# A change to a kernel

A Trainium2 kernel in raw Bass. Each change is traced through the code before it is run; then its result is given, and at the end why.

## The inputs

From the reference program:

~~~python
D_MODEL = 1024
BATCH = 1
SEQ = 512
DEPTH = 2
GRID_W = 64
CTX_LEN = 256
N_AB = (DEPTH + 1) // 2
N_C = DEPTH // 2
A_HEADS = 8
A_KV_HEADS = 2
A_HEAD_DIM = 64
A_WIDTH = A_HEADS * A_HEAD_DIM
A_KV_WIDTH = A_KV_HEADS * A_HEAD_DIM
WINDOW = 128
Q_BLOCK = WINDOW
ROPE_BASE = 10000.0
B_WIDTH = D_MODEL // 2
CONV_W = 3
AB_IN_WIDTH = 2 * A_WIDTH + 2 * A_KV_WIDTH + 4 * B_WIDTH
AB_OUT_WIDTH = A_WIDTH + B_WIDTH
C_HEADS = 8
C_KEY_DIM = 128
C_VAL_DIM = D_MODEL // C_HEADS
C_F_WIDTH = C_HEADS * C_KEY_DIM
C_I_WIDTH = C_HEADS * C_VAL_DIM
C_IN_WIDTH = 3 * C_F_WIDTH + 2 * C_I_WIDTH
CHUNK = 32
DEEPNORM_ALPHA = (2 * DEPTH) ** 0.25
DEEPNORM_BETA = (8 * DEPTH) ** -0.25
LN_EPS = 1e-5
RMS_EPS = 1e-6
HEAD_DIM = 64
N_ATTN_HEADS = 8
N_KV_GROUPS = 2
GQA_RATIO = N_ATTN_HEADS // N_KV_GROUPS
ATTN_WIDTH = N_ATTN_HEADS * HEAD_DIM
N_MLP_GROUPS = 8
MLP_WIDTH = N_MLP_GROUPS * HEAD_DIM
MIX_WIDTH = ATTN_WIDTH + MLP_WIDTH
KV_WIDTH = N_KV_GROUPS * HEAD_DIM
N_BRANCH = 3
def setup_inputs(seed=0):
    out = dict(first_inputs(seed))
    for name, value in second_inputs(seed + 1).items():
        if name != "x":
            out[name + "_2"] = value
    return out
def setup_inputs(seed=0):
    import zlib
    import numpy as np
    out = dict(_drawn_inputs(seed))
    spreads = {}
    factors = {'ctx': 4.593,
     'sink_ab': 64.0,
     'gnorm_c': 8.0,
     'cmp_b1_2': 3.194,
     'gmlp_ln_g_2': 4.847,
     'gmlp_ln_b_2': 24.143,
     'conv_b_2': 2.672,
     'ple_norm_g_2': 7.341,
     'cmp_b2_2': 2.941}
    for name, (base, spread) in spreads.items():
        noise = np.random.default_rng([zlib.crc32(name.encode()), seed]).standard_normal(out[name].shape)
        drawn = base * np.exp(spread * noise) if base else spread * noise
        out[name] = __import__('jax').numpy.asarray(drawn.astype(out[name].dtype))
    for name, factor in factors.items():
        out[name] = (out[name] * factor).astype(out[name].dtype)
    return out
~~~

## The kernel

This version passes the check below. Parts that the changes do not touch are left out, as marked.

~~~python
import numpy as np
from contextlib import ExitStack
import concourse.bass as bass
from concourse import mybir
P = 128
D = 1024
L = 512
LC = 256
T = L + LC
KT = D // P
HD = 64
NH = 8
NT4 = 4
# ... lines 14 to 17 left out
FT = FF // P
# ... lines 19 to 25 stand in the diff
LN_EPS = 1e-5
RMS_EPS = 1e-6
NEG = -1e30
ASCALE = HD ** -0.5
KSCALE = P ** -0.5
SEG_ADA = [("ada0", 12), ("ada1", 12)]
# ... lines 32 to 35 left out
    at, out = 0, {}
# ... lines 37 to 40 left out
U0, NU0 = first_units(SEG_ADA)
U1, NU1 = first_units(SEG_AB)
UC, NUC = first_units(SEG_C)
# ... lines 44 to 47 left out
    at, out = 0, {}
# ... lines 49 to 52 left out
V1, NV1 = columns([("c", 8), ("cc", 8), ("b_ada0", 24), ("b_ada1", 24), ("ln_g0", 8), ("ln_b0", 8), ("ln_g1", 8),
                   ("ln_b1", 8), ("conv", 12), ("gnorm", 1)])
# ... lines 55 to 57 left out
CF, NCF = columns([("ident", P), ("ones", P), ("r1", P), ("r2", P), ("reset", L), ("one", LC), ("eps", 2)])
CG, NCG = columns([("tri", P), ("cos2", L), ("sin2", L), ("cosc", 64), ("sinc", 64), ("fold", 64)])
CA, NCA = columns([("cos1", L), ("sin1", L)])
CB, NCB = columns([("ident", P), ("up", P), ("low", P), ("cmp", NB * 32), ("scan", 2 * 8 * P)])
class Sems:
    def __init__(self, nc, es, tag):
        def sem(name):
            return es.enter_context(nc.semaphore(f"{name}_{tag}"))
        self.load = sem("load")
        self.load2 = sem("load2")
        self.store = sem("store")
        self.act_step = sem("act_step")
        self.dve_step = sem("dve_step")
        self.pe_tile = sem("pe_tile")
        self.act_out = sem("act_out")
        self.dve_out = sem("dve_out")
# ... lines 74 to 76 left out
        self.normed = sem("normed")
        self.flipped = sem("flipped")
        self.used = sem("used")
        self.copied = sem("copied")
        self.mixed = sem("mixed")
        self.squares = sem("squares")
        self.sums = sem("sums")
        self.ready = sem("ready")
# ... lines 85 to 93 left out
        self.summed = sem("summed")
# ... lines 95 to 108 left out
        self.res_scaled = sem("res_scaled")
        self.res_next = sem("res_next")
        self.rms_root = sem("rms_root")
# ... lines 112 to 119 stand in the diff
        self.turned = sem("turned")
        self.layer_var = sem("layer_var")
        self.layer_root = sem("layer_root")
        self.operand = sem("operand")
# ... lines 124 to 126 left out
        self.kept = sem("kept")
# ... lines 128 to 134 stand in the diff
    O = mybir.AluOpType
    AX = mybir.AxisListType.X
    es = ExitStack()
    with es:
# ... lines 139 to 141 left out
        cf = sb("cf", NCF)
        cb = sb("cb", NCB, bf16)
        v1 = sb("v1", NV1)
        mod = sb("mod", 2 * 48)
        cond = sb("cond", 32)
        psb = es.enter_context(nc.psum_tensor("ps", [P, 8 * 512], f32))
        X = xb_[:, :].rearrange("p (k t) -> p k t", k=KT)
        PS = psb[:, :].rearrange("p (b n) -> p b n", b=8)
# ... lines 150 to 157 left out
        def modv(l, part, who, j):
            c = l * 48 + (part * 8 + j) * 2 + who
            return mod[:, c:c + 1]
        ident, ones = const("ident"), const("ones")
        class Carve:
            def __init__(self, at, memory):
                self.at, self.memory = at, memory
            def __call__(self, n):
# ... lines 166 to 168 left out
                return self.memory[:, a:a + n]
        sets = [Sems(nc, es, "a"), Sems(nc, es, "b")]
# ... lines 171 to 200 stand in the diff
                self.arrived, self.hi, self.split = arrived, hi, split
            def raw(self, n):
                return self.raws[n % RAW]
            def high(self, n):
                return self.highs[n % SLOTS]
            def low(self, n):
# ... lines 207 to 216 stand in the diff
                    self.fetch(sp, src, n)
            def split_high(self, act, n, free=None):
                act.wait_ge(self.arrived[n % RAW], 16 * (n // RAW + 1))
                if free:
                    act.wait_ge(*free)
                nc.scalar.activation(self.high(n), self.raw(n), A.Copy).then_inc(self.hi, 1)
            def split_low(self, eng, n, by_pool=False):
                eng.wait_ge(self.hi, n + 1)
                (nc.gpsimd if by_pool else nc.vector).tensor_tensor(self.low(n), self.raw(n), self.high(n).bitcast(f32), O.subtract)\
                    .then_inc(self.split, 1)
# ... lines 227 to 232 left out
        class SplitTiles:
            def __init__(self, S, src, high, low):
# ... lines 235 to 359 stand in the diff
        x_high, x_low = shsb("x_high", KT * T, f32r), shsb("x_low", KT * T, f32r)
        xh = [x_high[:, k * T:(k + 1) * T] for k in range(KT)]
        xl = [x_low[:, k * T:(k + 1) * T] for k in range(KT)]
# ... lines 363 to 369 left out
        def absb(name, cols, dt=f32):
            return ab.enter_context(nc.sbuf_tensor(name, [P, cols], dt))
        ab_raw, ab_high, ab_low = absb("ab_raw", UNIT), absb("ab_high", UNIT, f32r), absb("ab_low", UNIT, f32r)
        ab_stream = SplitStream([place_raw[:, :], ab_raw[:, :]], [place_high[:, :], ab_high[:, :]],
                                [place_low[:, :], ab_low[:, :]], w_arrived[0:2], w_hi, w_split)
        arena1 = absb("arena1", 19300)
# ... lines 376 to 379 left out
        yin_at = c.at
        yin = c(KT * T).rearrange("p (j t) -> p j t", j=KT)
        ca = c(NCA)
        esink = c(16)
        nsink = esink[:, 0:8]
        ab_mark = c.at
        UP = T + 4
# ... lines 387 to 400 stand in the diff
                     + [("xb", j) for j in range(1, 4)] + [("cg", j) for j in range(4)]
# ... lines 402 to 413 left out
            with nc.Block() as block:
# ... lines 415 to 427 stand in the diff
                        if i >= 4:
                            old = tiles[i - 4]
                            pe.wait_ge(S.dve_out if old[0] in by_dve else S.act_out, count(old))
# ... lines 431 to 441 left out
                        if t[0] == "v":
                            for m in range(6):
                                ts = slice(m * P, (m + 1) * P)
                                for k in range(KT):
                                    last = product3(ps[:, ts], xh[k][:, ts], xl[k][:, ts], wh[:, k, :], wl[:, k, :],
                                                    k == 0, k == KT - 1)
# ... lines 448 to 462 stand in the diff
                            u = n // 2 + 1
                            ab_stream.split_high(act, u0 + u, (S.pe_tile, unit_done[u - SLOTS]) if u >= SLOTS else None)
# ... lines 465 to 472 left out
                def _(dve):
                    steps = [0]
                    def link(ins):
                        steps[0] += 1
                        ins.then_inc(S.dve_step, 1)
                        dve.wait_ge(S.dve_step, steps[0])
# ... lines 479 to 499 left out
                    def rotate(j):
# ... lines 501 to 503 left out
                            .then_inc(S.dve_out, 1)
# ... lines 505 to 516 stand in the diff
                                link(nc.vector.memset(upad, 0.0))
                        elif kind == "cg":
# ... lines 519 to 521 left out
        def stage_ab_attention():
# ... lines 523 to 534 left out
            for n in range(NQ):
                loc = list(range(max(0, n - 1), min(NB - 1, n + 1) + 1)) if n < NB else []
                for rp in range(2):
                    G = 2 * n + rp
# ... lines 539 to 559 left out
            with nc.Block() as block:
                @block.sync
                def _(sp):
                    sp.sem_clear(N.range)
# ... lines 564 to 628 left out
                def _(act):
# ... lines 630 to 646 left out
                    def copy(u):
                        G, part, cs, ks = units[u]
                        w = len(cs) * len(ks) * P
                        if u >= 2:
# ... lines 651 to 653 left out
                            else:
                                act.wait_ge(S.used, middles)
                        for g in range(2):
# ... lines 657 to 662 stand in the diff
                            if s in last_of:
# ... lines 664 to 669 stand in the diff
                    def link(ins):
                        steps[0] += 1
                        ins.then_inc(S.dve_step, 1)
                        dve.wait_ge(S.dve_step, steps[0])
# ... lines 674 to 725 left out
                    for s in range(NU_ + LAG + 1):
# ... lines 727 to 734 left out
                        if s > LAG:
# ... lines 736 to 742 stand in the diff
            sq, total = c(KT * L).rearrange("p (k t) -> p k t", k=KT), c(L)
            assert c.at <= yin_at
            c = Carve(ab_mark, arena1)
            ring = [c(UNIT) for _ in range(3)]
# ... lines 747 to 757 left out
            with nc.Block() as block:
                @block.sync
                def _(sp):
                    def unit(u):
                        if u >= 3:
                            sp.wait_ge(S.used, u - 2)
                        sp.dma_start(ring[u % 3], d["w1"][U0["ada1"] + u]).then_inc(w_arrived[2 + u % 3], 16)
# ... lines 765 to 787 left out
                def _(pool):
                    done = [0]
                    def add(out, a, b):
# ... lines 791 to 793 left out
                        nc.gpsimd.tensor_tensor(out, a, b, O.add).then_inc(S.pooled, 1)
                    def gather(who, k):
                        out = total[:, 0:(L, LC)[who]]
# ... lines 797 to 806 stand in the diff
                        pool.wait_ge(S.squares, k + 2)
                        add(sq[:, k, :], sq[:, k, :], sq[:, k + 1, :])
                    pool.wait_ge(S.sums, 1)
# ... lines 810 to 820 stand in the diff
                    for k in range(0, KT, 2):
                        low(1, k)
                @block.tensor
                def _(pe):
                    def tile(i):
                        u, cols, ts = u0 + i // 2, slice((i % 2) * P, (i % 2 + 1) * P), spans[i // KT]
                        if i >= 4:
                            pe.wait_ge(S.dve_out, i - 3)
# ... lines 829 to 839 stand in the diff
                        if u == 0:
                            pe.wait_ge(S.act_step, 1)
# ... lines 842 to 849 left out
                    def flip(b):
                        pe.wait_ge(S.act_out, b + 1)
                        if b == 4:
                            pe.wait_ge(S.ready, 2)
                        for j in range(4):
                            last = nc.tensor.matmul(PS[:, 7, 8 * b + 2 * j:8 * b + 2 * j + 2],
# ... lines 856 to 875 stand in the diff
# ... lines 876 to 892 left out
                def _(act):
# ... lines 894 to 900 left out
                    def squares(who):
                        if who:
                            act.wait_ge(S.sums, 2)
                        for k in range(KT):
                            act.wait_ge(S.layer_var, KT * who + k + 1)
                            nc.scalar.activation(sq[:, k, 0:(L, LC)[who]], X[:, k, spans[who]], A.Square)\
                                .then_inc(S.squares, 1)
                    def root(who):
# ... lines 909 to 916 stand in the diff
                    act.wait_ge(S.ready, 1)
                    nc.scalar.activation(cond_[:, :, 0:2], v1[:, 0:16].rearrange("p (w k) -> p k w", w=2), A.Silu)\
                        .then_inc(S.act_step, 1)
# ... lines 920 to 929 left out
                    split(u0 + 6)
# ... lines 931 to 944 stand in the diff
                    turn(4)
# ... lines 946 to 953 stand in the diff
                    steps = [0]
                    def link(ins):
                        steps[0] += 1
                        ins.then_inc(S.dve_step, 1)
                        dve.wait_ge(S.dve_step, steps[0])
# ... lines 959 to 964 left out
                    def low(n):
                        ab_stream.split_low(dve, n)
# ... lines 967 to 1017 left out
                    for k in range(KT):
# ... lines 1019 to 1040 stand in the diff
        def stage_out1():
            S, N = stage_sems()
            u0 = UC["c_out"]
            yt = [v[:, 0:L] for v in xh], [v[:, 0:L] for v in xl]
            tiles_in = SplitTiles(S, [yh[:, k, :] for k in range(KT)], *yt)
            with nc.Block() as block:
                @block.sync
# ... lines 1048 to 1056 stand in the diff
                        nc.scalar.activation(X[:, k, 0:L], X[:, k, 0:L], A.Identity, bias=vec1("ln_b0", k),
                                             scale=vec1("ln_g0", k)).then_inc(S.res_scaled, 1)
# ... lines 1059 to 1087 left out
        def stage_layer_norm(l, W, sq, tmp, start=None):
# ... lines 1089 to 1092 left out
            with nc.Block() as block:
                @block.sync
                def _(sp):
                    sp.sem_clear(N.range)
                    if start:
                        sp.wait_ge(S.load, start(sp, S))
# ... lines 1099 to 1124 left out
                def _(dve):
# ... lines 1126 to 1132 left out
                    dve.wait_ge(S.dve_step, 1)
                    dve.wait_ge(S.squares, KT)
# ... lines 1135 to 1141 stand in the diff
        ab.close()
        hgrn = ExitStack()
        def csb(name, cols, dt=f32):
            return hgrn.enter_context(nc.sbuf_tensor(name, [P, cols], dt))
# ... lines 1146 to 1190 left out
                def _(sp):
                    sp.sem_clear(N.range)
                    c_stream.load(sp, src_c, RAW, UC["c_out"] + 2 + RAW)
                @block.gpsimd
                def _(pool):
                    for n in range(SLOTS, UC["c_out"] + 2):
                        c_stream.split_low(pool, n, by_pool=True)
# ... lines 1198 to 1200 left out
                    def link(ins):
                        steps[0] += 1
                        ins.then_inc(S.dve_step, 1)
                        dve.wait_ge(S.dve_step, steps[0])
# ... lines 1205 to 1349 left out
                    def link(ins):
                        steps[0] += 1
                        ins.then_inc(S.act_step, 1)
                        act.wait_ge(S.act_step, steps[0])
                    def high(units):
                        for n in units:
                            m = n - SLOTS
                            c_stream.split_high(act, n, (S.pe_tile, 10 * (m // 10) + UNIT_DONE[m % 10]))
# ... lines 1358 to 1588 left out
        rows = c(NR2)
# ... lines 1590 to 1595 left out
        sq = c(KT * L).rearrange("p (k t) -> p k t", k=KT)
# ... lines 1597 to 1633 left out
            def high(self, n):
                s = (self.count(n) - 1) % SLOTS
                return w_high[:, s * UNIT:(s + 1) * UNIT]
            def low(self, n):
                s = (self.count(n) - 1) % SLOTS
                return w_low[:, s * UNIT:(s + 1) * UNIT]
            def fetch(self, sp, n):
                sp.dma_start(self.raw(n), d["w2"][n // NU2, ORDER2[n % NU2], :, :]).then_inc(w_arrived[n % RAW], 16)
            def start(self, sp):
                sp.sem_clear(w_range)
                for n in range(RAW):
                    self.fetch(sp, n)
# ... lines 1646 to 1653 left out
            def arrived(self, eng, n):
                eng.wait_ge(w_arrived[n % RAW], 16 * (n // RAW + 1))
# ... lines 1656 to 1671 left out
        raw, high, low = stream2.raw, stream2.high, stream2.low
        split_low = stream2.split_low
        def split_high(act, S, a, n):
            stream2.split_high(act, n, S.pe_tile, n - SLOTS - a + 1)
# ... lines 1676 to 1730 left out
                    def _(sp):
                        sp.sem_clear(N.range)
                        stream2.load(sp, base + 2, base + 16)
# ... lines 1734 to 1755 left out
                        def unit(name):
                            n = base + unit_of[name]
                            return [v.rearrange("p (k n) -> p k n", k=KT) for v in (stream2.high(n), stream2.low(n))]
# ... lines 1759 to 1892 left out
                            last = nc.tensor.matmul(sc[:, n, :, :, :].rearrange("p g r k -> p (g r) k"), constb("ident"), m, start=False, stop=(n % 2 == 1))
# ... lines 1894 to 1900 left out
                                last = nc.tensor.transpose(flat("turn")[:, (2 * n + g) * P:(2 * n + g + 1) * P],
                                                           e[:, n, g, :], ident)
# ... lines 1903 to 1981 left out
                        def link(ins):
                            steps[0] += 1
                            ins.then_inc(S.dve_step, 1)
                            dve.wait_ge(S.dve_step, steps[0])
                        def low(n):
                            stream2.split_low(dve, base + n)
# ... lines 1988 to 2146 left out
                    def _(sp):
                        sp.sem_clear(N.range)
# ... lines 2149 to 2247 left out
                        def link(ins):
                            steps[0] += 1
                            ins.then_inc(S.dve_step, 1)
                            dve.wait_ge(S.dve_step, steps[0])
# ... lines 2252 to 2629 left out
                        def link(ins):
                            steps[0] += 1
                            ins.then_inc(S.dve_step, 1)
                            dve.wait_ge(S.dve_step, steps[0])
# ... lines 2634 to 2655 left out
                        def join(m, s):
                            finished(f"dn{8 + m}{'AB'[s]}")
                            v = fbuf[:, 2 * m:2 * m + 2, halves[s]]
                            nc.vector.tensor_tensor(v, v, half_bank(s, m), O.add).then_inc(S.joined, 1)
# ... lines 2660 to 2769 left out
        S, N = stage_sems()
        with nc.Block() as block:
            @block.sync
            def _(sp):
                sp.dma_start(d["out"], X[:, :, 0:L]).then_inc(S.store, 16)
                sp.wait_ge(S.store, 16)
# ... lines 2776 to 2825 left out
    ca = np.concatenate([np.tile(np.cos(ang), (2, 1)), np.tile(np.sin(ang), (2, 1))], axis=1).astype(np.float32)
# ... lines 2827 to 2865 left out
    parts = np.split(w, 5, axis=1)
# ... lines 2867 to 2876 left out
        q, kc, vc, ks, vs, kw, vw, zg, zu, zv = np.split(
            w, np.cumsum([512, 128, 128, 128, 128, 128, 128, 24, 512]), axis=1)
# ... lines 2879 to 2926 left out
~~~

## The check

Each version is built for the chip and then run in the instruction-level simulator with its race detector on. The run must end, and the outputs must be finite and agree with the reference within bounds. A version can fail by a data race, a semaphore race, a deadlock, NaN or inf, wrong values, a read of memory that it has not written, or a refusal by the build. The simulator fills memory that was never written with NaN and refuses most reads of bytes that still belong to an earlier tile. The race detector takes semaphore waits and drains, with what follows from them, as order. Queue order serves between TensorE's matmuls and transposes, except in the row-tile case below; on another engine it does not order a compute instruction's write after an earlier compute instruction's read, whatever the distance. It also counts as data races, when nothing orders them, two engines on one PSUM bank and 32-partition quadrant, reads included; two matmuls from different row tiles of one tiling mode into one bank and quadrant; and two Pool instructions in which different Q7 cores both read or both write the same 16 partitions, the cores being counted from each operand's start partition. A wait on an engine's compute instruction covers its earlier compute instructions. Most reads of SBUF or PSUM bytes last written under another tensor's name are refused, padding included.

## Change 1, to the kernel above

~~~diff
--- before.py
+++ after.py
@@ -19,7 +19,7 @@
 NCMP = 31
 UNIT = 2048
 HALF = UNIT // 2
-RING0 = 8
+RING0 = 12
 RAW = 2
 SLOTS = 2
 ALPHA = 4 ** 0.25
@@ -112,8 +112,6 @@
         self.rms_step = sem("rms_step")
         self.rms_scaled = sem("rms_scaled")
         self.rms_high = sem("rms_high")
-        self.rms_odd = sem("rms_odd")
-        self.rms_even = sem("rms_even")
         self.blocks = sem("blocks")
         self.gate_split = sem("gate_split")
         self.rtok = sem("rtok")
@@ -128,7 +126,7 @@
         self.joined = sem("joined")
         self.pooled = sem("pooled")
         self.range = range(self.load.num, self.pooled.num + 1)
-        assert len(self.range) == 64
+        assert len(self.range) == 62
 def program(nc, d):
     f32, f32r, bf16 = mybir.dt.float32, mybir.dt.float32r, mybir.dt.bfloat16
     A = mybir.ActivationFunctionType
@@ -171,30 +169,16 @@
         w_arrived = [es.enter_context(nc.semaphore(f"w_arrived{i}")) for i in range(RING0)]
         w_hi = es.enter_context(nc.semaphore("w_hi"))
         w_split = es.enter_context(nc.semaphore("w_split"))
+        x_arrived = [es.enter_context(nc.semaphore(f"x_arrived{i}")) for i in range(4)]
         c_hi = es.enter_context(nc.semaphore("c_hi"))
         c_split = es.enter_context(nc.semaphore("c_split"))
         w_used = es.enter_context(nc.semaphore("w_used"))
         w_range = range(w_arrived[0].num, w_used.num + 1)
-        assert len(w_range) == RING0 + 5
+        assert len(w_range) == RING0 + 9
         turn = [0]
         def stage_sems():
             turn[0] += 1
             return sets[turn[0] % 2], sets[(turn[0] + 1) % 2]
-        class Ring:
-            def __init__(self, memory, slots, total, first):
-                self.memory, self.slots, self.total, self.first = memory, slots, total, first
-            def unit(self, n):
-                return self.memory[:, (n % self.slots) * UNIT:(n % self.slots + 1) * UNIT]
-            def start(self, sp):
-                sp.sem_clear(w_range)
-                for n in range(self.slots):
-                    sp.dma_start(self.unit(n), d["w1"][self.first + n]).then_inc(w_arrived[n], 16)
-            def issue(self, sp, a, b, tile_done, per_unit=1):
-                for n in range(a + self.slots, min(b + self.slots, self.total)):
-                    sp.wait_ge(tile_done, (n - self.slots - a + 1) * per_unit)
-                    sp.dma_start(self.unit(n), d["w1"][self.first + n]).then_inc(w_arrived[n % self.slots], 16)
-            def arrived(self, pe, n):
-                pe.wait_ge(w_arrived[n % self.slots], 16 * (n // self.slots + 1))
         class SplitStream:
             def __init__(self, raws, highs, lows, arrived, hi, split):
                 self.raws, self.highs, self.lows = raws, highs, lows
@@ -207,10 +191,6 @@
                 return self.lows[n % SLOTS]
             def fetch(self, sp, src, n):
                 sp.dma_start(self.raw(n), src(n)).then_inc(self.arrived[n % RAW], 16)
-            def start(self, sp, src):
-                sp.sem_clear(w_range)
-                for n in range(RAW):
-                    self.fetch(sp, src, n)
             def load(self, sp, src, a, b):
                 for n in range(a, b):
                     sp.wait_ge(self.split, n - RAW + 1)
@@ -235,125 +215,18 @@
                 self.S, self.src, self.high, self.low = S, src, high, low
             def split_high(self, act, k):
                 nc.scalar.activation(self.high[k], self.src[k], A.Copy).then_inc(self.S.rms_high, 1)
-            def split_low(self, eng, which, k):
-                if k >= 0 and k % 2 == which:
-                    eng.wait_ge(self.S.rms_high, k + 1)
-                    (nc.vector if which else nc.gpsimd).tensor_tensor(
-                        self.low[k], self.src[k], self.high[k].bitcast(f32), O.subtract)\
-                        .then_inc(self.S.rms_odd if which else self.S.rms_even, 1)
+            def split_low(self, dve, k):
+                dve.wait_ge(self.S.rms_high, k + 1)
+                nc.vector.tensor_tensor(self.low[k], self.src[k], self.high[k].bitcast(f32), O.subtract)\
+                    .then_inc(self.S.operand, 1)
             def on_act(self, act):
-                for k in range(KT):
+                for k in range(len(self.src)):
                     self.split_high(act, k)
             def on_dve(self, dve):
-                for k in range(KT):
-                    self.split_low(dve, 1, k)
-            def on_pool(self, pool):
-                for k in range(KT):
-                    self.split_low(pool, 0, k)
+                for k in range(len(self.src)):
+                    self.split_low(dve, k)
             def tile(self, pe, k):
-                if k % 2:
-                    pe.wait_ge(self.S.rms_odd, k // 2 + 1)
-                else:
-                    pe.wait_ge(self.S.rms_even, k // 2 + 1)
-        ada = ExitStack()
-        ada_ring = Ring(ada.enter_context(nc.sbuf_tensor("ada_ring", [P, RING0 * UNIT], f32)), RING0, 12, 0)
-        arena0 = ada.enter_context(nc.sbuf_tensor("arena0", [P, 24 * P], f32))
-        padded = ada.enter_context(nc.sbuf_tensor("padded", [P, KT * 32], f32))
-        picks = ada.enter_context(nc.sbuf_tensor("picks", [P, 2], f32))
-        raw_cb = ada.enter_context(nc.sbuf_tensor("raw_cb", [P, NCB], f32))
-        cond_pad = padded[:, :].rearrange("p (k x) -> p k x", k=KT)
-        def stage_load():
-            S, N = stage_sems()
-            with nc.Block() as block:
-                @block.sync
-                def _(sp):
-                    sp.sem_clear(N.range)
-                    sp.dma_start(v1[:, :], d["v1"]).then_inc(S.load, 16)
-                    sp.dma_start(cf[:, :], d["cf"]).then_inc(S.load, 16)
-                    ada_ring.start(sp)
-                    sp.wait_ge(S.load, 32)
-                @block.scalar
-                def _(act):
-                    act.wait_ge(S.load, 32)
-                    act.wait_ge(S.ready, 1)
-                    nc.scalar.activation(cond_pad[:, :, 0:2], v1[:, 0:16].rearrange("p (w k) -> p k w", w=2), A.Silu)\
-                        .then_inc(S.act_out, 1)
-                @block.vector
-                def _(dve):
-                    nc.vector.memset(padded[:, :], 0.0).then_inc(S.ready, 1)
-                    dve.wait_ge(S.load, 32)
-                    nc.vector.tensor_reduce(picks[:, :], ident.rearrange("p (g x) -> p x g", g=4)[:, 0:2, :], AX, O.add)\
-                        .then_inc(S.dve_out, 1)
-        def stage_mod():
-            S, N = stage_sems()
-            rowsT = arena0[:, 0:24 * P]
-            with nc.Block() as block:
-                @block.sync
-                def _(sp):
-                    sp.sem_clear(N.range)
-                    ada_ring.issue(sp, 0, 12, S.pe_tile)
-                    sp.dma_start(X[:, :, 0:L], d["xT"]).then_inc(S.load, 16)
-                    sp.dma_start(X[:, :, L:T], d["ctxT"]).then_inc(S.load, 16)
-                    sp.dma_start(raw_cb[:, :], d["cb"]).then_inc(S.load2, 16)
-                    sp.wait_ge(S.load, 32)
-                @block.tensor
-                def _(pe):
-                    def flip(b):
-                        pe.wait_ge(S.act_out, b + 1)
-                        for j in range(4 * b, 4 * b + 4):
-                            last = nc.tensor.matmul(PS[:, 6, 2 * j:2 * j + 2], rowsT[:, j * P:(j + 1) * P],
-                                                    picks[:, :], start=True, stop=True)
-                        last.then_inc(S.flipped, 1)
-                    for u in range(12):
-                        ada_ring.arrived(pe, u)
-                        w = ada_ring.unit(u).rearrange("p (k n) -> p k n", k=KT)
-                        for k in range(KT):
-                            g = slice(32 * (k % 4), 32 * (k % 4) + 32)
-                            last = nc.tensor.matmul(PS[g, u // 2, (u % 2) * 256:(u % 2 + 1) * 256],
-                                                    cond_pad[:, k, :], w[:, k, :], start=(k < 4), stop=(k >= 4))
-                        last.then_inc(S.pe_tile, 1)
-                        if u % 2 and u > 1:
-                            flip(u // 2 - 1)
-                    flip(5)
-                @block.scalar
-                def _(act):
-                    for b in range(6):
-                        act.wait_ge(S.pe_tile, 2 * b + 2)
-                        nc.scalar.activation(rowsT[:, b * 512:(b + 1) * 512], PS[:, b, :], A.Copy)\
-                            .then_inc(S.act_out, 1)
-                @block.vector
-                def _(dve):
-                    b = v1[:, V1["b_ada0"][0]:V1["b_ada0"][1]]
-                    m = mod[:, 0:48]
-                    dve.wait_ge(S.flipped, 6)
-                    nc.vector.tensor_tensor(m.rearrange("p (j w) -> p j w", w=2),
-                                            PS[:, 6, 0:48].rearrange("p (j w) -> p j w", w=2),
-                                            b.unsqueeze(2).to_broadcast([P, 24, 2]), O.add).then_inc(S.dve_step, 1)
-                    dve.wait_ge(S.dve_step, 1)
-                    nc.vector.tensor_scalar(m[:, 16:32], m[:, 16:32], 1.0, None, O.add)
-                    dve.wait_ge(S.load2, 16)
-                    nc.vector.tensor_copy(cb[:, :], raw_cb[:, :]).then_inc(S.dve_out, 1)
-        stage_load()
-        stage_mod()
-        ada.close()
-        def stage_modulate(dst, start):
-            S, N = stage_sems()
-            with nc.Block() as block:
-                @block.sync
-                def _(sp):
-                    sp.sem_clear(N.range)
-                    start(sp)
-                @block.vector
-                def _(dve):
-                    for k in range(KT):
-                        for who, (a, b) in enumerate(((0, L), (L, T))):
-                            nc.vector.tensor_scalar(dst[:, k, a:b], X[:, k, a:b], modv(0, 1, who, k),
-                                                    modv(0, 0, who, k), O.mult, O.add).then_inc(S.dve_out, 1)
-                @block.scalar
-                def _(act):
-                    for k in range(KT):
-                        act.wait_ge(S.dve_out, 2 * k + 2)
-                        nc.scalar.mul(X[:, k, :], X[:, k, :], ALPHA)
+                pe.wait_ge(self.S.operand, k + 1)
         shared = ExitStack()
         def shsb(name, cols, dt=f32):
             return shared.enter_context(nc.sbuf_tensor(name, [P, cols], dt))
@@ -387,14 +260,130 @@
         upad = c(NT4 * UP).rearrange("p (j t) -> p j t", j=NT4)
         yc = c(NT4 * UP).rearrange("p (j t) -> p j t", j=NT4)
         xbt = yc[:, :, 0:T]
+        raw_cb = arena1[:, ab_mark:ab_mark + NCB]
         def src_ab(n):
             return d["w1"][NU0 + (n if n < NU1 else n - 4)]
         C_ORDER = [4, 5, 0, 3, 2, 8, 9, 1, 6, 7]
         def src_c(n):
             return d["wc"][10 * (n // 10) + C_ORDER[n % 10] if n < UC["c_out"] else n]
+        def stage_start():
+            S, N = stage_sems()
+            c = Carve(0, arena1)
+            ring = [c(UNIT) for _ in range(2)]
+            assert c.at <= yin_at
+            c = Carve(ab_mark, arena1)
+            ring += [c(UNIT) for _ in range(3)]
+            padded_, picks_ = c(KT * 32), c(2)
+            cond_ = padded_.rearrange("p (k x) -> p k x", k=KT)
+            rows = [ca[:, 0:512], ca[:, 512:1024]]
+            arrived = w_arrived[7:12]
+            chunks = [slice(2 * i, 2 * i + 2) for i in range(4)]
+            tiles_in = SplitTiles(S, [yin[:, k, :] for k in range(KT)], xh, xl)
+            with nc.Block() as block:
+                @block.sync
+                def _(sp):
+                    def unit(u):
+                        if u >= 5:
+                            sp.wait_ge(S.used, u - 4)
+                        sp.dma_start(ring[u % 5], d["w1"][U0["ada0"] + u]).then_inc(arrived[u % 5], 16)
+                    sp.sem_clear(N.range)
+                    sp.sem_clear(w_range)
+                    sp.dma_start(v1[:, :], d["v1"]).then_inc(S.load, 16)
+                    sp.dma_start(cf[:, :], d["cf"]).then_inc(S.load2, 16)
+                    for u in range(8):
+                        unit(u)
+                    ab_stream.fetch(sp, src_ab, 0)
+                    for i, ks in enumerate(chunks):
+                        sp.dma_start(X[:, ks, 0:L], d["xT"][:, ks, :]).then_inc(x_arrived[i], 16)
+                        sp.dma_start(X[:, ks, L:T], d["ctxT"][:, ks, :]).then_inc(x_arrived[i], 16)
+                    for u in range(8, 12):
+                        unit(u)
+                    ab_stream.fetch(sp, src_ab, 1)
+                    sp.wait_ge(S.load, 16)
+                    sp.wait_ge(S.load2, 16)
+                @block.tensor
+                def _(pe):
+                    def flip(b):
+                        pe.wait_ge(S.act_out, b + 1)
+                        for j in range(4):
+                            last = nc.tensor.matmul(PS[:, 6 + b // 4, 8 * b + 2 * j:8 * b + 2 * j + 2],
+                                                    rows[b % 2][:, j * P:(j + 1) * P], picks_, start=True, stop=True)
+                        last.then_inc(S.flipped, 1)
+                    for u in range(12):
+                        pe.wait_ge(arrived[u % 5], 16 * (u // 5 + 1))
+                        if u == 0:
+                            pe.wait_ge(S.act_step, 1)
+                        w = ring[u % 5].rearrange("p (k n) -> p k n", k=KT)
+                        for k in range(KT):
+                            g = slice(32 * (k % 4), 32 * (k % 4) + 32)
+                            last = nc.tensor.matmul(PS[g, u // 2, (u % 2) * 256:(u % 2 + 1) * 256],
+                                                    cond_[:, k, :], w[:, k, :], start=(k < 4), stop=(k >= 4))
+                        last.then_inc(S.used, 1)
+                        if u == 2:
+                            pe.wait_ge(S.ready, 2)
+                        if u % 2 == 0 and 2 <= u < 8:
+                            flip(u // 2 - 1)
+                        if u == 7:
+                            flip(3)
+                    flip(4)
+                    flip(5)
+                @block.scalar
+                def _(act):
+                    def turn(b):
+                        act.wait_ge(S.used, 2 * b + 2)
+                        if b >= 2:
+                            act.wait_ge(S.flipped, b - 1)
+                        nc.scalar.activation(rows[b % 2], PS[:, b, :], A.Copy).then_inc(S.act_out, 1)
+                    act.wait_ge(S.load, 16)
+                    act.wait_ge(S.ready, 1)
+                    nc.scalar.activation(cond_[:, :, 0:2], v1[:, 0:16].rearrange("p (w k) -> p k w", w=2), A.Silu)\
+                        .then_inc(S.act_step, 1)
+                    for b in range(4):
+                        turn(b)
+                    ab_stream.split_high(act, 0)
+                    for k in range(KT):
+                        act.wait_ge(S.dve_out, 2 * k + 2)
+                        tiles_in.split_high(act, k)
+                        if k == 5:
+                            turn(4)
+                    for k in range(KT):
+                        nc.scalar.mul(X[:, k, :], X[:, k, :], ALPHA)
+                        if k == 3:
+                            turn(5)
+                @block.vector
+                def _(dve):
+                    steps = [0]
+                    def link(ins):
+                        steps[0] += 1
+                        ins.then_inc(S.dve_step, 1)
+                        dve.wait_ge(S.dve_step, steps[0])
+                    def modulation(parts, bank, b):
+                        v = slice(16 * parts[0], 16 * parts[-1] + 16)
+                        bias = v1[:, V1["b_ada0"][0] + 8 * parts[0]:V1["b_ada0"][0] + 8 * parts[-1] + 8]
+                        dve.wait_ge(S.flipped, b)
+                        link(nc.vector.tensor_tensor(mod[:, v].rearrange("p (j w) -> p j w", w=2),
+                                                     PS[:, bank, v].rearrange("p (j w) -> p j w", w=2),
+                                                     bias.unsqueeze(2).to_broadcast([P, 8 * len(parts), 2]), O.add))
+                    nc.vector.memset(padded_, 0.0).then_inc(S.ready, 1)
+                    dve.wait_ge(S.load2, 16)
+                    nc.vector.tensor_reduce(picks_, ident.rearrange("p (g x) -> p x g", g=4)[:, 0:2, :], AX, O.add)\
+                        .then_inc(S.ready, 1)
+                    dve.wait_ge(S.load, 16)
+                    modulation((0, 1), 6, 4)
+                    link(nc.vector.tensor_scalar(mod[:, 16:32], mod[:, 16:32], 1.0, None, O.add))
+                    ab_stream.split_low(dve, 0)
+                    for k in range(KT + 1):
+                        if k < KT:
+                            if k % 2 == 0:
+                                dve.wait_ge(x_arrived[k // 2], 32)
+                            for who, (a, b) in enumerate(((0, L), (L, T))):
+                                nc.vector.tensor_scalar(yin[:, k, a:b], X[:, k, a:b], modv(0, 1, who, k),
+                                                        modv(0, 0, who, k), O.mult, O.add).then_inc(S.dve_out, 1)
+                        if k:
+                            tiles_in.split_low(dve, k - 1)
+                    modulation((2,), 7, 6)
         def stage_ab_in():
             S, N = stage_sems()
-            tiles_in = SplitTiles(S, [yin[:, k, :] for k in range(KT)], xh, xl)
             u0 = U1["ab_in"]
             tiles = ([("q", j) for j in range(4)] + [("k", 0), ("v", 0), ("ga", 0), ("r", 0), ("ga", 1), ("r", 1),
                      ("ga", 2), ("r", 2), ("ga", 3), ("r", 3), ("xb", 0), ("r", 4)]
@@ -415,13 +404,12 @@
                 @block.sync
                 def _(sp):
                     sp.sem_clear(N.range)
+                    ab_stream.load(sp, src_ab, RAW, RAW + 1)
                     sp.dma_start(ca, d["ca"]).then_inc(S.load, 16)
                     sp.dma_start(nsink, d["sink"]).then_inc(S.load, 16)
-                    ab_stream.load(sp, src_ab, RAW, 13 + RAW + 1)
+                    sp.dma_start(raw_cb, d["cb"]).then_inc(S.load2, 16)
+                    ab_stream.load(sp, src_ab, RAW + 1, 13 + RAW + 1)
                     sp.wait_ge(S.load, 32)
-                @block.gpsimd
-                def _(pool):
-                    tiles_in.on_pool(pool)
                 @block.tensor
                 def _(pe):
                     for i, t in enumerate(tiles):
@@ -448,15 +436,11 @@
                         else:
                             for a, b in ((0, L), (L, T)):
                                 for k in range(KT):
-                                    if i + a == 0:
-                                        tiles_in.tile(pe, k)
                                     last = product3(ps[:, a:b], wh[:, k, :], wl[:, k, :], xh[k][:, a:b],
                                                     xl[k][:, a:b], k == 0, k == KT - 1)
                         last.then_inc(S.pe_tile, 1)
                 @block.scalar
                 def _(act):
-                    ab_stream.split_high(act, u0)
-                    tiles_in.on_act(act)
                     for i, (kind, j) in enumerate(tiles):
                         n = weight_tile.get((kind, j), 1)
                         if n % 2 == 0:
@@ -505,12 +489,13 @@
                         link(nc.vector.tensor_tensor(x, x, cos1, O.mult))
                         dve.wait_ge(S.dve_out, count(("r", j)))
                         link(nc.vector.tensor_tensor(x, x, part, O.add))
-                    ab_stream.split_low(dve, u0)
-                    tiles_in.on_dve(dve)
-                    dve.wait_ge(S.load, 32)
                     for i, (kind, j) in enumerate(tiles):
                         if weight_tile.get((kind, j), 1) % 2 == 0:
                             ab_stream.split_low(dve, u0 + weight_tile[(kind, j)] // 2 + 1)
+                        if i == 2:
+                            dve.wait_ge(S.load2, 16)
+                            link(nc.vector.tensor_copy(cb[:, :], raw_cb))
+                            dve.wait_ge(S.load, 32)
                         if kind == "r":
                             rotate(j)
                             if j == NT4:
@@ -657,6 +642,8 @@
                             act.wait_ge(S.flipped, 2 * u + g + 1)
                             nc.scalar.activation(pt[u % 2][:, g, 0:w], PS[:, 4 + g, 0:w], A.Copy)\
                                 .then_inc(S.copied, 1)
+                    for k in range(NT4, KT):
+                        nc.scalar.activation(xh[k], yin[:, k, :], A.Copy).then_inc(S.rms_high, 1)
                     for s in range(NU_ + LAG):
                         if s < NU_:
                             exps(s)
@@ -664,6 +651,11 @@
                                 joint(last_of.index(s))
                         if s >= LAG:
                             copy(s - LAG)
+                @block.gpsimd
+                def _(pool):
+                    for k in range(NT4, KT):
+                        pool.wait_ge(S.rms_high, k - NT4 + 1)
+                        nc.gpsimd.tensor_tensor(xl[k], yin[:, k, :], xh[k].bitcast(f32), O.subtract)
                 @block.vector
                 def _(dve):
                     steps = [0]
@@ -736,7 +728,8 @@
                             out(s - LAG - 1)
         def stage_mid():
             S, N = stage_sems()
-            tiles_in = SplitTiles(S, [yin[:, k, :] for k in range(KT)], xh, xl)
+            tiles_in = SplitTiles(S, [yin[:, k, :] for k in range(NT4)], xh, xl)
+            ORDER = [4, 5, 6, 7, 0, 1, 2, 3]
             modulated = yin
             u0, u_end = U1["ab_out"], U1["ab_out"] + 8
             c = Carve(0, arena1)
@@ -797,10 +790,9 @@
                         pool.wait_ge(S.dve_out, KT * who + k + 1)
                         add(out, X[:, 0, spans[who]] if k == 1 else out, X[:, k, spans[who]])
                     def low(who, k):
-                        pool.wait_ge(S.rms_high, KT * (who + 1) + k + 1)
+                        pool.wait_ge(S.rms_high, NT4 + KT * who + k + 1)
                         nc.gpsimd.tensor_tensor(xl[k][:, spans[who]], modulated[:, k, spans[who]],
                                                 xh[k][:, spans[who]].bitcast(f32), O.subtract)
-                    tiles_in.on_pool(pool)
                     for k in range(1, KT):
                         gather(0, k)
                     for k in range(0, KT, 2):
@@ -810,11 +802,7 @@
                     for k in range(1, 6):
                         gather(1, k)
                     pool.wait_ge(S.pe_tile, KT)
-                    for k in range(4):
-                        low(0, k)
-                    for k in range(6, KT):
-                        gather(1, k)
-                    for k in range(4, KT):
+                    for k in range(KT):
                         low(0, k)
                     for n in range(2):
                         c_stream.split_low(pool, n, by_pool=True)
@@ -829,11 +817,11 @@
                         ab_stream.ready(pe, u)
                         wh, wl = [w.rearrange("p (k n) -> p k n", k=KT)[:, :, cols]
                                   for w in (ab_stream.high(u), ab_stream.low(u))]
-                        for k in range(KT):
-                            if i == 0:
+                        for k in ORDER:
+                            if i == 0 and k < NT4:
                                 tiles_in.tile(pe, k)
                             last = product3(bank(i), wh[:, k, :], wl[:, k, :], xh[k][:, ts], xl[k][:, ts],
-                                            k == 0, k == KT - 1)
+                                            k == ORDER[0], k == ORDER[-1])
                         last.then_inc(S.pe_tile, 1)
                     def unit(u):
                         pe.wait_ge(w_arrived[2 + u % 3], 16 * (u // 3 + 1))
@@ -856,20 +844,22 @@
                                                     rows[b % 2][:, j * P:(j + 1) * P], picks_, start=True, stop=True)
                         last.then_inc(S.flipped, 1)
                     def mean(who):
-                        pe.wait_ge(S.pooled, (7, 18)[who])
                         if who:
+                            pe.wait_ge(S.joined, 1)
                             pe.wait_ge(S.layer_root, 1)
+                        else:
+                            pe.wait_ge(S.pooled, 7)
                         nc.tensor.matmul(stat(who), ones, total[:, 0:(L, LC)[who]], start=True, stop=True)\
                             .then_inc(S.sums, 1)
                     def variance(who):
                         pe.wait_ge(S.layer_var, KT * (who + 1))
-                        for k in range(0, KT, 1 if who else 2):
+                        for k in range(0, KT, 2):
                             if who:
-                                pe.wait_ge(S.squares, KT + k + 1)
+                                pe.wait_ge(S.summed, k // 2 + 1)
                             else:
                                 pe.wait_ge(S.pooled, 7 + k // 2 + 1)
                             last = nc.tensor.matmul(stat(who), ones, sq[:, k, 0:(L, LC)[who]], start=(k == 0),
-                                                    stop=(k == (KT - 1 if who else KT - 2)))
+                                                    stop=(k == KT - 2))
                         last.then_inc(S.sums, 1)
                     for i in range(2 * KT):
                         tile(i)
@@ -909,8 +899,18 @@
                         act.wait_ge(S.sums, 2 * who + 2)
                         nc.scalar.activation(rstd[:, spans[who]], stat(who), A.Sqrt, bias=const("eps")[:, 0:1],
                                              scale=1.0 / D).then_inc(S.layer_root, 1)
+                    def modulate(who, k):
+                        act.wait_ge(S.normed, KT * who + k + 1)
+                        nc.scalar.activation(modulated[:, k, spans[who]], X[:, k, spans[who]], A.Identity,
+                                             bias=offset[:, k, who:who + 1], scale=factor[:, k, who:who + 1])\
+                            .then_inc(S.res_scaled, 1)
                     def high(who, k):
-                        act.wait_ge(S.res_scaled, KT * who + k + 1)
+                        if who == 0:
+                            act.wait_ge(S.res_scaled, k + 1)
+                        elif k % 2:
+                            act.wait_ge(S.res_next, k // 2 + 1)
+                        else:
+                            act.wait_ge(S.res_scaled, KT + k // 2 + 1)
                         nc.scalar.activation(xh[k][:, spans[who]], modulated[:, k, spans[who]], A.Copy)\
                             .then_inc(S.rms_high, 1)
                     tiles_in.on_act(act)
@@ -931,14 +931,10 @@
                     root(0)
                     split(u0 + 7)
                     act.wait_ge(S.ready, 3)
-                    act.wait_ge(S.rms_odd, KT // 2)
-                    act.wait_ge(S.rms_even, KT // 2)
+                    act.wait_ge(S.operand, NT4)
                     for k in range(KT + 1):
                         if k < KT:
-                            act.wait_ge(S.normed, k + 1)
-                            nc.scalar.activation(modulated[:, k, 0:L], X[:, k, 0:L], A.Identity,
-                                                 bias=offset[:, k, 0:1], scale=factor[:, k, 0:1])\
-                                .then_inc(S.res_scaled, 1)
+                            modulate(0, k)
                         if k:
                             high(0, k - 1)
                     squares(1)
@@ -946,8 +942,12 @@
                     for n in range(2):
                         c_stream.split_high(act, n, (S.pe_tile, 2 * KT))
                     root(1)
-                    for k in range(KT):
+                    modulate(1, 0)
+                    for k in range(0, KT, 2):
+                        if k + 2 < KT:
+                            modulate(1, k + 2)
                         high(1, k)
+                        high(1, k + 1)
                     turn(5)
                 @block.vector
                 def _(dve):
@@ -1019,22 +1019,32 @@
                         norm(0, k)
                         if k == 3:
                             join(12)
-                    for i in range(13, 16):
-                        join(i)
+                    join(13)
+                    join(14)
+                    dve.wait_ge(S.pooled, 16)
+                    dve.wait_ge(S.dve_out, 15)
+                    link(nc.vector.tensor_tensor(total[:, 0:LC], total[:, 0:LC], X[:, 6, L:T], O.add))
+                    join(15)
+                    dve.wait_ge(S.dve_out, 16)
+                    nc.vector.tensor_tensor(total[:, 0:LC], total[:, 0:LC], X[:, 7, L:T], O.add).then_inc(S.joined, 1)
                     centre(1)
+                    for k in range(0, KT, 2):
+                        dve.wait_ge(S.squares, KT + k + 2)
+                        nc.vector.tensor_tensor(sq[:, k, 0:LC], sq[:, k, 0:LC], sq[:, k + 1, 0:LC], O.add)\
+                            .then_inc(S.summed, 1)
                     inverse(1)
                     dve.wait_ge(S.normed, KT)
                     for k in range(KT + 2):
                         if k < KT:
                             norm(1, k)
-                        if 1 <= k <= KT:
+                        if k >= 2 and k % 2 == 0:
                             j = k - 1
                             dve.wait_ge(S.normed, KT + j + 1)
                             nc.vector.tensor_scalar(modulated[:, j, L:T], X[:, j, L:T], factor[:, j, 1:2],
-                                                    offset[:, j, 1:2], O.mult, O.add).then_inc(S.res_scaled, 1)
-                        if k >= 2 and k % 2:
+                                                    offset[:, j, 1:2], O.mult, O.add).then_inc(S.res_next, 1)
+                        if k >= 3 and k % 2:
                             j = k - 2
-                            dve.wait_ge(S.rms_high, 2 * KT + j + 1)
+                            dve.wait_ge(S.rms_high, NT4 + KT + j + 1)
                             nc.vector.tensor_tensor(xl[j][:, L:T], modulated[:, j, L:T], xh[j][:, L:T].bitcast(f32),
                                                     O.subtract)
                     modulation((2,), 6)
@@ -1048,9 +1058,6 @@
                 def _(sp):
                     sp.sem_clear(N.range)
                     c_stream.load(sp, src_c, u0 + 2 + RAW, NUC)
-                @block.gpsimd
-                def _(pool):
-                    tiles_in.on_pool(pool)
                 @block.scalar
                 def _(act):
                     def residual(k):
@@ -1135,7 +1142,7 @@
                     for k in range(KT):
                         nc.vector.tensor_tensor(X[:, k, 0:W], X[:, k, 0:W], tmp[:, 0:W], O.mult)\
                             .then_inc(S.normed, 1)
-        stage_modulate(yin, lambda sp: ab_stream.start(sp, src_ab))
+        stage_start()
         stage_ab_in()
         stage_ab_attention()
         stage_mid()
~~~

### Trace

1. Hunks in order.
- RING0 goes 8→12. rms_odd and rms_even are dropped and the set length becomes 62. x_arrived[4] is added to w_range, which is asserted to be RING0+9.
- Ring and SplitStream.start are removed.
- SplitTiles puts all lows on Vector, counted by `operand`.
- stage_load, stage_mod and stage_modulate are replaced by stage_start in arena1, with banks 0 to 7.
- raw_cb becomes a view of arena1 at ab_mark.
- ab_in loses its operand split and gains the cb load and cast.
- Attention gains ACT copies and Pool subtracts for k 4..7.
- mid uses four split tiles, ORDER, Vector sums in `total` and `sq`, and context modulation shared by ACT and Vector.
- out1 loses its Pool block.

2. Semaphore counts. 64−2 = 62. w_range holds 12 arrived, hi, split, 4 x_arrived, c_hi, c_split, used = 21 = 12+9. Two sets give 124, plus 21: 145, below the 256 on the core, of which some are reserved. Stage parity: three old stages become one, so stage_ab_in still takes sets[0].

3. Can a wait in stage_start meet `sp.sem_clear(w_range)` out of order? PE's first `pe.wait_ge(arrived[0], 16)` is met only by a DMA that SP issues after the clear. ACT raises w_hi only after w_arrived[0], Vector raises w_split only after w_hi, and x_arrived is likewise raised by later DMAs. Each wait follows the clear through its increment. Start uses w_arrived 7..11, ab_stream 0..1, mid 2..4. The indices of c_stream are left out; if they are 5 and 6 nothing is shared.

4. The ada ring, five slots. SP issues 0..4. Unit 5 waits used 1, unit 7 used 3, unit 8 used 4, unit 11 used 7. PE u=0 waits 16 on slot 0 and act_step 1; u=8 waits 32 on slot 3; u=11 waits 16·3 = 48 on slot 1, fed by units 1, 6, 11. A slot is refilled only after its former wait has passed, so one DMA per semaphore is in flight.

5. Does the start stage lock up? PE raises used to 3 at u=2, then waits ready 2, which Vector gives after cf; cf was issued before the units. flip(0) waits act_out 1, and turn(0) needs used 2. turn(2) needs used 6 and flipped 1; turn(3) needs used 8 and flipped 2; flip(3) runs at u=7. Vector's modulation needs flipped 4, then w_hi 1 after turn(3). Vector at k=6 waits rms_high 6, raised before turn(4). turn(4) needs used 10, and SP reaches unit 9 with no wait on Vector. turn(5) needs used 12 and flipped 4. flip(5) gives flipped 6 for the last modulation. No cycle.

6. PSUM in start. flip(0..3) writes bank 6 columns 0..31; flip(4), flip(5) write bank 7 columns 32..47. Vector reads bank 6 after flipped 4, when PE has no more writes there, and bank 7 after 6. ACT reads bank b after used 2b+2, with PE on later banks. The groups with `start=(k < 4)` land on four different quadrants; the second unit of a bank uses disjoint columns after the first group is finished. The Trainium skill's PSUM page says a first_mm clears only bits, so the first half's data stays.

7. SBUF in start. ring[0:2] covers 0..4095, asserted below yin_at. rows lie in ca, whose DMA comes in the next block. rows[b%2] is rewritten only after flipped b−1, that is flip(b−2). picks_ and padded_ are written before PE reads them. The carve needs 3·2048+256+2 = 6402 columns after ab_mark; yin_at is left out, so the total cannot be formed. The old conv buffers took 6176 there, and mid also carves three units plus more.

8. X, yin and splits. k=0 waits x_arrived[0] 32, two DMAs of 16; k=6 waits x_arrived[3]. The `+1.0` is linked before modv is read. ACT waits dve_out 2k+2, writes xh[k]; Vector waits rms_high k+1 and writes xl[k]. Scaling X by ALPHA follows dve_out 16, so every Vector read of X is finished. In place on ACT it touches DMA-written bytes, ordered through Vector.

9. ab_in. `ab_stream.load(sp, src_ab, RAW, RAW + 1)` refills raw slot 0 after w_split 1, already raised. Unit 1 was fetched in start. xh and xl were finished before the block ended, so PE needs only the weight wait. raw_cb: NCB = 384+4·32+2048 = 2560 columns, within upad's 4·772 = 3088. Does the upad memset meet the cast? Both are on Vector, and the cast at i=2 is linked ahead of the memset in the "r" branch; xbt begins at 3088, past raw_cb. The load wait now stands at i=2; the first rotation is at i=7. Whether q0 or q1 reads ca is left out, though rotate holds cos1.

10. Attention. ACT writes xh[4..7] from yin, Pool waits rms_high 1..4 and writes xl. Do the attention buffers alias x_high, or is yin[4..7] still being made? Those lines are left out. Printed conv buffers belong to ab_in, and nothing printed puts attention scratch in x_high. SBUF operands suit Pool, and all start at partition 0, so each core keeps its own rows.

11. mid, first half. rms_high: 4 from on_act, then high(0,k) gives 5+k, and Pool low waits NT4+k+1: equal. PE starts at k=4, stops at k=3, and waits operand only for k<4. ACT waits operand 4 before overwriting yin. The on_dve call is among omitted, unchanged lines.

12. mid, `total`. Pool counts 7 + 4 + 5 = 16; Vector waits pooled 16 after join(14), and gather(1,5) needs dve_out 14, so no cycle. Vector adds X[6] (linked), join(15), waits dve_out 16, adds X[7], raises joined. PE mean(1) waits joined 1. The earlier PE read of total is ordered by Pool's wait on sums 1.

13. mid, `sq`. Vector at k=6 waits squares 16, sums into sq[6], summed 4. PE reads k 0,2,4,6 with waits 1..4, start at 0, stop at 6. ACT's squares(1) follow sums 2, after PE's old read.

14. mid, context modulation. ACT even: res_scaled 9, 10, 11, 12; high(1,2) waits 8+1+1 = 10. Vector odd: res_next 1..4; high(1,3) waits 2. Vector k=3 waits rms_high 14, which needs modulate(1,2), whose norm was issued at k=2. k=5 needs 16, behind modulate(1,4), norm done at k=4. k=7 needs 18, behind modulate(1,6), done at 6. k=9 needs 20: high(1,7) needs res_next 4, given at k=8. No cycle. Writes to xh context follow ACT's pe_tile 16 wait; Pool and Vector lows inherit it.

15. out1. All eight lows are now on Vector, with operand 1..8 matching tile(k). No printed wait on rms_odd or rms_even remains.

16. Weighing. No printed line yields a fault. The riskiest new access is the early write of xh[4..7] in attention, closed on the xl side by `pool.wait_ge(S.rms_high, k - NT4 + 1)` but dependent on unseen placement. Next is raw_cb over upad, closed by the linked cast at i=2. The forecast is a pass.

Verdict before the run: it passes the check (chance of passing: 80 in 100).

### Result

The version passed the check. It also gave the right result on a Trainium2 chip.

## Why change 1 passed

A near version failed with a data race:

~~~text
RaceCondition: Single-core race (core 0)
READ(x) without proper synchronization with prior op WRITE(x) which is DVE instruction #371, but this READ is only synchronized with DVE instructions through #370.
Prior Instruction I-4286 : DVE TensorScalarPtr wait:S[pe_tile_a]>=15 out=[dt.float32@x_set+5120:[[6144, 128], [1, 256]]] in=[dt.float32@ps_set+1024:[[4096, 128], [1, 256]], dt.float32@mod_set+45:[[96, 128], [1, 1]], dt.float32@x_set+5120:[[6144, 128], [1, 256]]] op0=AluOpType.mult reverse0=False op1=AluOpType.add reverse1=False apply_transpose=False is_tensor_scalar_addr=False is_scalar_tensor_tensor=True is_tensor_tensor_scan=False negate_second_output=False  update:S[dve_out_a]++1
[cut]
~~~

From that version to this one:

~~~diff
--- before.py
+++ after.py
@@ -1023,4 +1023,5 @@
                     join(14)
                     dve.wait_ge(S.pooled, 16)
+                    dve.wait_ge(S.dve_out, 15)
                     link(nc.vector.tensor_tensor(total[:, 0:LC], total[:, 0:LC], X[:, 6, L:T], O.add))
                     join(15)
~~~

The easiest place to break is the context total in `stage_mid`. Pool used to gather tiles 6 and 7, each after `pool.wait_ge(S.dve_out, KT * who + k + 1)`. Now Pool stops at k=5, and Vector itself adds `X[:, 6, L:T]` and `X[:, 7, L:T]`. `join(14)` has just written the first of these.

`dve.wait_ge(S.pooled, 16)` does not cover that write: the count is 7+4+5, and its last gather needs only `dve_out` 14. The 15th increment is `join(14)`, and `dve.wait_ge(S.dve_out, 15)` waits for it. The 16 before the second add covers `join(15)`, and `link` orders the two adds on `total`.

The near version lacks only the wait for 15. Its message names a Vector write to `x_set+5120`, which is 6·768+512, the context part of tile 6, with `update:S[dve_out_a]++1`. The unordered read is likely the first added sum; the cut message does not name it.

The deciding rule is that issue order on Vector does not make a read after a write safe. The Trainium skill's VectorE page says so, and the message agrees. The near version on a chip: not run. That page's stale reads with no wait between two consecutive ops make harm possible.

The trace in hindsight. The forecast was right, but step 12 closed the crucial place only in part. It named `dve_out` 16 before tile 7 and the link, and passed over the wait for 15 before tile 6. It had the figures for it: pooled 16 reaches only 14. Step 16 ranked the early `xh[4..7]` write and `raw_cb` as riskiest instead. Steps 3, 7, 9, 10 and 11 leaned on left-out lines: the `c_stream` indices, `yin_at`, the readers of `ca`, the attention buffers and the `on_dve` call. The pass, in the simulator and on a chip, shows no failure there.

To carry over. When a sum moves from another engine onto the engine that writes its operand, check that each read follows a wait that covers that write (on its own increment or on that of a later compute instruction of that engine) or an explicit drain, and count how far any wait through the other engine really reaches.
